# A change to a kernel

A Trainium2 kernel in Tile. Each change is traced through the code before it is run; then its result is given, and at the end why.

## The inputs

From the reference program:

~~~python
D_MODEL = 1024
BATCH = 1
SEQ = 1024
DEPTH = 2
MIX_WIDTH = D_MODEL
CONV_CH = MIX_WIDTH // 2
CONV_WIDTH = 31
SG_CH = MIX_WIDTH - CONV_CH
SG_HEADS = 4
SG_HEAD_DIM = SG_CH // SG_HEADS
SG_CHUNK = 128
IN_AB = 2 * CONV_CH + 2 * SG_CH
DIFF_HEAD_DIM = 64
DIFF_HEADS = D_MODEL // (2 * DIFF_HEAD_DIM)
Q_BLOCK = 128
N_BUCKETS = 32
MAX_DISTANCE = 128
D_FF = 4 * D_MODEL
N_EVEN = (DEPTH + 1) // 2
N_ODD = DEPTH // 2
RMS_EPS = 1e-6
LN_EPS = 1e-5
SUBLN_EPS = 1e-5
kernel_name = "hybrid_conv_gmlp_diffattn_adaln_encoder"
_drawn_inputs = setup_inputs
def setup_inputs(seed: int = 0) -> dict:
    key = jax.random.key(seed)
    ks = iter(jax.random.split(key, 40))
    nrm = lambda shape, s: jax.random.normal(next(ks), shape, jnp.float32) * s
    gain = lambda shape: 1.0 + nrm(shape, 0.02)
    D = D_MODEL
    return {
        "x": nrm((BATCH, SEQ, D), 1.0),
        "c": nrm((BATCH, D), 1.0),
        "mix_norm_g": gain((DEPTH, D)),
        "mix_mod_w": nrm((DEPTH, D, 3 * D), 0.5 * D ** -0.5),
        "mix_mod_b": nrm((DEPTH, 3 * D), 0.02),
        "ab_w_in": nrm((N_EVEN, D, IN_AB), D ** -0.5),
        "conv_w": nrm((N_EVEN, CONV_WIDTH, CONV_CH), CONV_WIDTH ** -0.5),
        "conv_b": nrm((N_EVEN, CONV_CH), 0.02),
        "conv_ln_g": gain((N_EVEN, CONV_CH)),
        "conv_ln_b": nrm((N_EVEN, CONV_CH), 0.02),
        "sg_ln_g": gain((N_EVEN, SG_CH)),
        "sg_ln_b": nrm((N_EVEN, SG_CH), 0.02),
        "sg_w": nrm((N_EVEN, SG_HEADS, SG_CHUNK, SG_CHUNK), SG_CHUNK ** -0.5),
        "sg_b": nrm((N_EVEN, SG_HEADS, SG_CHUNK), 0.02),
        "ab_w_out": nrm((N_EVEN, MIX_WIDTH, D), MIX_WIDTH ** -0.5),
        "attn_w_qkv": nrm((N_ODD, D, 3 * D), D ** -0.5),
        "lam_q1": nrm((N_ODD, DIFF_HEAD_DIM), 0.1),
        "lam_k1": nrm((N_ODD, DIFF_HEAD_DIM), 0.1),
        "lam_q2": nrm((N_ODD, DIFF_HEAD_DIM), 0.1),
        "lam_k2": nrm((N_ODD, DIFF_HEAD_DIM), 0.1),
        "subln_g": gain((N_ODD, 2 * DIFF_HEAD_DIM)),
        "attn_w_out": nrm((N_ODD, D, D), D ** -0.5),
        "rel_bias_table": nrm((N_BUCKETS, DIFF_HEADS), 0.2),
        "mlp_norm_g": gain((DEPTH, D)),
        "mlp_mod_w": nrm((DEPTH, D, 3 * D), 0.5 * D ** -0.5),
        "mlp_mod_b": nrm((DEPTH, 3 * D), 0.02),
        "mlp_w1": nrm((DEPTH, D, D_FF), D ** -0.5),
        "mlp_w2": nrm((DEPTH, D_FF, D), D_FF ** -0.5),
        "final_norm_g": gain((D,)),
    }
def setup_inputs(seed=0):
    import zlib
    import numpy as np
    out = dict(_drawn_inputs(seed))
    spreads = {}
    factors = {'mix_norm_g': 8.0,
     'conv_b': 64.0,
     'conv_ln_g': 64.0,
     'conv_ln_b': 64.0,
     'sg_ln_g': 8.0,
     'sg_ln_b': 8.0,
     'sg_b': 8.0,
     'lam_q1': 3.654,
     'lam_q2': 5.672,
     'lam_k2': 4.53,
     'subln_g': 64.0,
     'rel_bias_table': 28.517,
     'mlp_norm_g': 4.735,
     'final_norm_g': 7.55}
    for name, (base, spread) in spreads.items():
        noise = np.random.default_rng([zlib.crc32(name.encode()), seed]).standard_normal(out[name].shape)
        drawn = base * np.exp(spread * noise) if base else spread * noise
        out[name] = __import__('jax').numpy.asarray(drawn.astype(out[name].dtype))
    for name, factor in factors.items():
        out[name] = (out[name] * factor).astype(out[name].dtype)
    return out
~~~

## The kernel

This version passes the check below.

~~~python
import math
from contextlib import ExitStack
import numpy as np
import concourse.bass as bass
import concourse.tile as tile
from concourse import mybir
from concourse._compat import with_exitstack
F32 = mybir.dt.float32
F32R = mybir.dt.float32r
AF = mybir.ActivationFunctionType
ALU = mybir.AluOpType
SB = bass.MemoryType.SB
PSUM = bass.MemoryType.PSUM
DRAM = bass.MemoryType.DRAM
P = 128
D = 1024
T = 1024
KT = D // P
C = 512
NC = T // C
H = 8
FF = 4096
NBLK = 8
LAM_INIT = 0.8 - 0.6 * math.exp(-0.3)
RMS_EPS = 1e-6
LN_EPS = 1e-5
TAPS = 31
PAD = TAPS // 2
DVE_TAPS = 21
V_MIXG, V_MLPG, V_FING = 0, 16, 32
V_MODB = 40
V_CW = V_MODB + 96
V_CB = V_CW + 124
V_CLG, V_CLB = V_CB + 4, V_CB + 8
V_SLG, V_SLB = V_CB + 12, V_CB + 16
V_SUB = V_CB + 20
NV = V_SUB + 1
@with_exitstack
def trunk(ctx: ExitStack, tc: tile.TileContext, t_in, out):
    nc = tc.nc
    dve, act, pool, pe, sp = nc.vector, nc.scalar, nc.gpsimd, nc.tensor, nc.sync
    def f32(ap):
        return ap.bitcast(F32)
    def opened(**kw):
        return tc.tile_pool(reuse_waits="tile", **kw)
    const = ctx.enter_context(tc.tile_pool(name="const", bufs=1))
    dram = ctx.enter_context(tc.tile_pool(name="dram", bufs=1, space=DRAM))
    wp = ctx.enter_context(tc.tile_pool(name="wp", bufs=3))
    hp = ctx.enter_context(tc.tile_pool(name="hp", bufs=1))
    tmp = ctx.enter_context(tc.tile_pool(name="tmp", bufs=1))
    small = ctx.enter_context(tc.tile_pool(name="small", bufs=6))
    vec = const.tile([P, NV], F32, name="vec")
    mod = const.tile([P, 96], F32, name="mod")
    gA = const.tile([P, 32], F32, name="gA")
    ones = const.tile([P, P], F32, name="ones")
    ident = const.tile([P, P], F32, name="ident")
    pool.memset(ones, 1.0)
    eps_r = const.tile([P, 1], F32, name="eps_r")
    eps_l = const.tile([P, 1], F32, name="eps_l")
    pool.memset(eps_r, RMS_EPS)
    pool.memset(eps_l, LN_EPS)
    def load(dst, src):
        sp.dma_start(out=dst, in_=src)
    def prep(src):
        raw = wp.tile([P, D], F32, name="raw", tag="raw", bufs=3)
        load(raw, src)
        hi = wp.tile([P, D], F32R, name="whi", tag="whi", bufs=3)
        lo = wp.tile([P, D], F32R, name="wlo", tag="wlo", bufs=3)
        act.copy(out=hi, in_=raw)
        pool.tensor_tensor(out=lo, in0=raw, in1=f32(hi), op=ALU.subtract)
        return hi, lo
    class Stream:
        def __init__(self, srcs, ahead=2):
            self.srcs, self.ahead, self.got, self.n = srcs, ahead, {}, 0
        def get(self, i):
            while self.n < min(len(self.srcs), i + 1 + self.ahead):
                self.got[self.n] = prep(self.srcs[self.n])
                self.n += 1
            return self.got[i]
    def mm3(ps, wh, wl, ah, al, first, last):
        pe.matmul(ps, wh, ah, start=first, stop=False)
        pe.matmul(ps, wh, al, start=False, stop=False)
        pe.matmul(ps, wl, ah, start=False, stop=last)
    def kcol(k):
        return slice(k * P, (k + 1) * P)
    condp = ExitStack()
    cond = condp.enter_context(tc.tile_pool(name="cond", bufs=1, side="right"))
    cact = cond.tile([P, D], F32, name="cact")
    load(cact, bass.AP(t_in["c"].tensor, t_in["c"].offset, [[0, P], [1, D]]))
    csig = wp.tile([P, D], F32, name="raw", tag="raw", bufs=3)
    act.activation(out=csig, in_=cact, func=AF.Sigmoid)
    dve.tensor_tensor(out=cact, in0=cact, in1=csig, op=ALU.mult)
    def mod_unit(d, n, on_dve):
        raw = wp.tile([P, D], F32, name="raw", tag="raw", bufs=3)
        load(raw, t_in["modw"][d, n])
        acc = mod[:, d * 24 + n:d * 24 + n + 1]
        if on_dve:
            dve.tensor_tensor_reduce(out=raw, in0=raw, in1=cact, op0=ALU.mult, op1=ALU.add,
                                     scale=1.0, scalar=0.0, accum_out=acc)
        else:
            pool.tensor_tensor(out=raw, in0=raw, in1=cact, op=ALU.mult)
            act.activation(out=raw, in_=raw, func=AF.Copy, accum_out=acc)
    G_COL = [V_MIXG, V_MLPG, V_MIXG + 8, V_MLPG + 8]
    def mod_fin(d, n0, n1):
        cols = slice(d * 24 + n0, d * 24 + n1)
        vb = slice(V_MODB + d * 24 + n0, V_MODB + d * 24 + n1)
        dve.tensor_tensor(out=mod[:, cols], in0=mod[:, cols], in1=vec[:, vb], op=ALU.add)
        if 8 <= n0 < 16:
            a, b = n0 - 8, n1 - 8
            dve.scalar_tensor_tensor(out=gA[:, d * 8 + a:d * 8 + b], in0=mod[:, cols], scalar=1.0,
                                     in1=vec[:, G_COL[d] + a:G_COL[d] + b], op0=ALU.add, op1=ALU.mult)
    def shift(d, m):
        return mod[:, d * 24 + m:d * 24 + m + 1]
    def gate(d, m):
        return mod[:, d * 24 + 16 + m:d * 24 + 17 + m]
    def gcol(d, m):
        return gA[:, d * 8 + m:d * 8 + m + 1]
    def vcol(v):
        return vec[:, v:v + 1]
    background = []
    def bg(n=1):
        for _ in range(n):
            if background:
                background.pop(0)()
    def queue_mod(d, groups):
        for n0 in groups:
            for n in range(n0, n0 + 8):
                on_dve = n % 2 == 0 if d == 0 else False
                background.append(lambda d=d, n=n, on_dve=on_dve: mod_unit(d, n, on_dve))
            background.append(lambda d=d, n0=n0: mod_fin(d, n0, n0 + 8))
    NOSYNC = mybir.DependencyInfo(mybir.DependencyClass.NoSync, mybir.DependencyReason.DATA)
    def pin(after):
        t = act.preload_act_table_set("natural_log_exp_and_others")
        tc.add_manual_dep(t.ins, after.ins.name, NOSYNC, reason="table load")
        return t
    def rstd_of(ps, n, eps_t, width=C, after=None):
        ln = tmp.tile([P, C], F32, name="ln", tag="ln")[:, :width]
        with ExitStack() as st:
            if after is not None:
                st.enter_context(tc.issue_after(pin(after).ins))
            act.activation(out=ln, in_=ps, func=AF.Ln, scale=1.0 / n, bias=eps_t)
        r = tmp.tile([P, C], F32, name="r", tag="r", bufs=2)[:, :width]
        act.activation(out=r, in_=ln, func=AF.Exp, scale=-0.5)
        v = tmp.tile([P, C], F32, name="v", tag="ht", bufs=2)[:, :width]
        dve.tensor_scalar(out=v, in0=ps, scalar1=1.0 / n, scalar2=eps_t, op0=ALU.mult, op1=ALU.add)
        t = ln
        dve.tensor_tensor(out=t, in0=r, in1=r, op=ALU.mult)
        dve.scalar_tensor_tensor(out=t, in0=t, scalar=-0.5, in1=v, op0=ALU.mult, op1=ALU.mult)
        dve.scalar_tensor_tensor(out=r, in0=t, scalar=1.5, in1=r, op0=ALU.add, op1=ALU.mult)
        return r
    class Norm:
        def __init__(self, psum, on_pe=False):
            self.psum, self.on_pe = psum, on_pe
            self.s, self.n, self.rstd, self.last = {}, {}, {}, {}
        def add(self, c, xt, width=C):
            n = self.n[c] = self.n.get(c, 0) + 1
            sq = tmp.tile([P, C], F32, name="sq", tag="sq", bufs=2)[:, :width]
            act.activation(out=sq, in_=xt, func=AF.Square)
            if self.on_pe:
                if n == 1:
                    self.s[c] = self.psum.tile([P, C], F32, name="ps", tag="mm")
                self.last[c] = pe.matmul(self.s[c], ones, sq, start=n == 1, stop=n == KT)
            elif n == 1:
                self.s[c] = sq
            elif n == 2:
                ss = tmp.tile([P, C], F32, name="ss", tag="ss", bufs=2)[:, :width]
                dve.tensor_tensor(out=ss, in0=self.s[c], in1=sq, op=ALU.add)
                self.s[c] = ss
            else:
                dve.tensor_tensor(out=self.s[c], in0=self.s[c], in1=sq, op=ALU.add)
        def fin(self, c, width=C, pinned=False):
            if not self.on_pe:
                ps = self.psum.tile([P, C], F32, name="ps", tag="mm")[:, :width]
                self.last[c] = pe.matmul(ps, ones, self.s[c], start=True, stop=True)
                self.s[c] = ps
            self.rstd[c] = rstd_of(self.s[c], D, eps_r, width, self.last[c] if pinned else None)
        def h(self, c, m, xt, d):
            t = tmp.tile([P, C], F32, name="ht", tag="ht", bufs=2)
            dve.scalar_tensor_tensor(out=t, in0=xt, scalar=gcol(d, m), in1=self.rstd[c], op0=ALU.mult, op1=ALU.mult)
            hh = hp.tile([P, C], F32R, name="hh", tag="h", bufs=32)
            hl = hp.tile([P, C], F32R, name="hl", tag="h", bufs=32)
            act.activation(out=hh, in_=t, func=AF.Identity, bias=shift(d, m))
            dve.scalar_tensor_tensor(out=hl, in0=t, scalar=shift(d, m), in1=f32(hh), op0=ALU.add, op1=ALU.subtract)
            return hh, hl
    def split(out_h, out_l, src, lo_eng=None):
        act.copy(out=out_h, in_=src)
        (lo_eng or dve).tensor_tensor(out=out_l, in0=src, in1=f32(out_h), op=ALU.subtract)
    def open_x():
        st = ExitStack()
        xp = st.enter_context(opened(name="xp", bufs=1, side="right"))
        return st, [[xp.tile([P, C], F32, name=f"x{m}_{c}") for c in range(NC)] for m in range(KT)]
    xst, x = open_x()
    load(vec, t_in["vec"])
    for c in range(NC):
        for m in range(KT):
            load(x[m][c], t_in["xT"][m][:, c * C:(c + 1) * C])
    def upd(ps, d, m, c, xin=None):
        xo = x[m][c]
        dve.scalar_tensor_tensor(out=xo, in0=ps, scalar=gate(d, m), in1=xo if xin is None else xin,
                                 op0=ALU.mult, op1=ALU.add)
    def gemm(ps, w, acts, ks, c, first=True, last=True):
        wh, wl = w
        for k in ks:
            mm3(ps, wh[:, kcol(k)], wl[:, kcol(k)], acts[k][c][0], acts[k][c][1],
                first and k == ks[0], last and k == ks[-1])
    ks8 = list(range(KT))
    def project(psum, get_w, acts, order, d, dn, pinned=False, part=None):
        def bank():
            return psum.tile([P, C], F32, name="ps", tag="mm")
        nrm = Norm(psum)
        hn = [[None] * NC for _ in range(KT)]
        if part is None:
            first, groups = 3, ([3, 4], [5, 6, 7])
            w = [get_w(m) for m in range(first)]
            for c in range(NC):
                po = [bank() for _ in range(first)]
                for k in order:
                    for m in range(first):
                        gemm(po[m], w[m], acts, [k], c, k == order[0], k == order[-1])
                for m in range(first):
                    upd(po[m], d, m, c)
        else:
            mid, (wh, wl) = part
            first, groups = len(mid), ([4], [5, 6, 7])
            k = order[-1]
            for c in range(NC):
                for m in range(first):
                    ps = bank()
                    mm3(ps, wh[:, kcol(m)], wl[:, kcol(m)], acts[k][c][0], acts[k][c][1], True, True)
                    upd(ps, d, m, c, mid[m][c])
        for m in range(first):
            nrm.add(0, x[m][0])
        for g in groups:
            w = [get_w(m) for m in g]
            for c in range(NC):
                if g[0] == 5 and c == 1:
                    for m in range(5):
                        nrm.add(1, x[m][1])
                for m, wm in zip(g, w):
                    ps = bank()
                    gemm(ps, wm, acts, order, c)
                    upd(ps, d, m, c)
                    if c == 0 or g[0] == 5:
                        nrm.add(c, x[m][c])
                if g[0] == 5:
                    nrm.fin(c, pinned=pinned and c == 0)
                    for m in range(KT):
                        hn[m][c] = nrm.h(c, m, x[m][c], dn)
        return hn
    with opened(name="mix", bufs=1) as mp, opened(name="mixps", bufs=8, space=PSUM) as psum:
        def bank():
            return psum.tile([P, C], F32, name="ps", tag="mm")
        nrm = Norm(psum, on_pe=True)
        for c in range(NC):
            for m in range(KT):
                nrm.add(c, x[m][c])
            nrm.fin(c, pinned=c == 0)
        h = [[None] * NC for _ in range(KT)]
        def stripes(name):
            return Stream([t_in[name][i] for i in range(4)], ahead=1)
        wg = stripes("wg")
        gps = None
        for k in range(KT):
            mod_unit(0, 8 + k, k < 2 or k % 2 == 1)
            mod_unit(0, k, k < 2 or k % 2 == 0)
            if k % 2 == 0:
                wg.get(k // 2)
            mod_fin(0, 8 + k, 9 + k)
            mod_fin(0, k, k + 1)
            for c in range(NC):
                h[k][c] = nrm.h(c, k, x[k][c], 0)
            if gps is None:
                gps = [[bank() for c in range(NC)] for m in range(4)]
            wh, wl = wg.get(k // 2)
            def part(m, c, kk):
                ws = slice((kk % 2) * C + m * P, (kk % 2) * C + (m + 1) * P)
                mm3(gps[m][c], wh[:, ws], wl[:, ws], h[kk][c][0], h[kk][c][1], kk == 0, kk == KT - 1)
            if k < KT - 2:
                for c in range(NC):
                    for m in range(4):
                        part(m, c, k)
            elif k == KT - 1:
                for m in (0, 2):
                    for c in range(NC):
                        for mm in (m, m + 1):
                            part(mm, c, k - 1)
                            part(mm, c, k)
        xst.close()
        sgw = mp.tile([P, 512], F32, name="sgw")
        sgb = mp.tile([P, 4, P], F32, name="sgb")
        load(sgw, t_in["sgw"])
        load(sgb.rearrange("p a b -> p (a b)"),
             bass.AP(t_in["sgb"].tensor, t_in["sgb"].offset, [[0, P], [1, 512]]))
        load(ident, t_in["ident"])
        padded = []
        def glu(i, c, pg, pv):
            if c == 0:
                a = mp.tile([P, T + 2 * PAD], F32, name="ap", tag="ap", bufs=4)
                pool.memset(a[:, 0:PAD], 0.0)
                pool.memset(a[:, PAD + T:], 0.0)
                padded.append(a)
            sg = tmp.tile([P, C], F32, name="sg", tag="ht", bufs=2)
            act.activation(out=sg, in_=pg, func=AF.Sigmoid)
            dve.tensor_tensor(out=padded[i][:, PAD + c * C:PAD + (c + 1) * C], in0=pv, in1=sg, op=ALU.mult)
        for i in range(2):
            for c in range(NC):
                glu(i, c, gps[2 * i][c], gps[2 * i + 1][c])
        wa = Stream([t_in["wa"][j] for i in (2, 3) for j in (4 + i, i)])
        for i in (2, 3):
            wgt, wvl = wa.get(2 * i - 4), wa.get(2 * i - 3)
            for c in range(NC):
                pg, pv = bank(), bank()
                gemm(pg, wgt, h, ks8, c)
                gemm(pv, wvl, h, ks8, c)
                glu(i, c, pg, pv)
        mr = ctx.enter_context(ExitStack())
        mrp = mr.enter_context(opened(name="mixr", bufs=1, side="right"))
        wv = stripes("wv")
        vps = [bank() for _ in range(8)]
        for j in range(4):
            wh, wl = wv.get(j)
            for t in range(8):
                for k in (2 * j, 2 * j + 1):
                    hh, hl = h[k][t // 4]
                    tok = slice((t % 4) * P, (t % 4 + 1) * P)
                    wc = slice((k % 2) * C, (k % 2 + 1) * C)
                    mm3(vps[t], hh[:, tok], hl[:, tok], wh[:, wc], wl[:, wc], k == 0, k == KT - 1)
        vg = []
        mv = small.tile([P, 8, 2], F32, name="mv", tag="mv", bufs=1)
        vr = small.tile([P, 8], F32, name="vr", tag="vr", bufs=1)
        for t in range(8):
            g = mrp.tile([P, C], F32, name="vg", tag="vg", bufs=8)
            act.activation(out=g, in_=vps[t], func=AF.Gelu)
            st6 = small.tile([P, 6], F32, name="st6", tag="st6")
            dve.bn_stats(out=st6, in_=g)
            dve.bn_aggr(out=mv[:, t, :], in_=st6)
            vg.append(g)
        act.activation(out=vr, in_=mv[:, :, 1], func=AF.Ln, bias=eps_l)
        act.activation(out=vr, in_=vr, func=AF.Exp, scale=-0.5)
        vv = small.tile([P, 8], F32, name="vv", tag="vv", bufs=1)
        vt = small.tile([P, 8], F32, name="vt", tag="vt", bufs=1)
        dve.tensor_scalar(out=vv, in0=mv[:, :, 1], scalar1=LN_EPS, scalar2=-0.5, op0=ALU.add, op1=ALU.mult)
        dve.tensor_tensor(out=vt, in0=vr, in1=vr, op=ALU.mult)
        dve.tensor_tensor(out=vt, in0=vt, in1=vv, op=ALU.mult)
        dve.scalar_tensor_tensor(out=vr, in0=vt, scalar=1.5, in1=vr, op0=ALU.add, op1=ALU.mult)
        for t in range(8):
            dve.tensor_scalar(out=vg[t], in0=vg[t], scalar1=mv[:, t, 0:1], scalar2=vr[:, t:t + 1],
                              op0=ALU.subtract, op1=ALU.mult)
        ps = bank()
        pe.matmul(ps, ones, sgw, start=True, stop=True)
        for g in range(4):
            dve.scalar_tensor_tensor(out=sgb[:, g, :], in0=ps[:, g * P:(g + 1) * P], scalar=vcol(V_SLB + g),
                                     in1=sgb[:, g, :], op0=ALU.mult, op1=ALU.add)
        wu = Stream([t_in["wa"][8 + i] for i in range(4)] + [t_in["wo0"][m] for m in range(KT)], ahead=1)
        zs = []
        for g in range(4):
            w = wu.get(g)
            us = []
            for c in range(NC):
                pu = bank()
                gemm(pu, w, h, ks8, c)
                u = mrp.tile([P, C], F32, name="u", tag="u", bufs=8)
                act.activation(out=u, in_=pu, func=AF.Gelu)
                pm = bank()
                for n in range(4):
                    pe.matmul(pm[:, n * P:(n + 1) * P], vg[c * 4 + n][:, g * P:(g + 1) * P],
                              sgw[:, g * P:(g + 1) * P], start=n == 0, stop=n == 3)
                tt = tmp.tile([P, C], F32, name="tt", tag="ht", bufs=2)
                dve.scalar_tensor_tensor(
                    out=tt.rearrange("p (n q) -> p n q", q=P), in0=pm.rearrange("p (n q) -> p n q", q=P),
                    scalar=vcol(V_SLG + g), in1=sgb[:, g:g + 1, :].broadcast_to([P, 4, P]),
                    op0=ALU.mult, op1=ALU.add)
                dve.tensor_tensor(out=u, in0=u, in1=tt, op=ALU.mult)
                us.append(u)
            zs.append(us)
        z = [[None] * NC for _ in range(KT)]
        def htile():
            return (hp.tile([P, C], F32R, name="zh", tag="h", bufs=32),
                    hp.tile([P, C], F32R, name="zl", tag="h", bufs=32))
        for c in range(NC):
            for g in range(4):
                z[4 + g][c] = htile()
                split(*z[4 + g][c], zs[g][c])
        mr.close()
        xst, x = open_x()
        for c in range(NC):
            for m in range(KT):
                load(x[m][c], t_in["xT"][m][:, c * C:(c + 1) * C])
        acc = []
        for i in range(4):
            a = padded[i]
            a0 = mp.tile([P, T], F32, name="a0", tag="cv", bufs=6)
            a1 = mp.tile([P, T], F32, name="a1", tag="cv", bufs=6)
            def cw(w):
                return vcol(V_CW + w * 4 + i)
            act.activation(out=a1, in_=a[:, DVE_TAPS:DVE_TAPS + T], func=AF.Copy, scale=cw(DVE_TAPS))
            for w in range(DVE_TAPS + 1, TAPS):
                pr = mp.tile([P, T], F32, name="pr", tag="pr", bufs=2)
                act.activation(out=pr, in_=a[:, w:w + T], func=AF.Copy, scale=cw(w))
                pool.tensor_tensor(out=a1, in0=a1, in1=pr, op=ALU.add)
            dve.tensor_scalar(out=a0, in0=a[:, 0:T], scalar1=cw(0), scalar2=vcol(V_CB + i), op0=ALU.mult, op1=ALU.add)
            for w in range(1, DVE_TAPS):
                dve.scalar_tensor_tensor(out=a0, in0=a[:, w:w + T], scalar=cw(w), in1=a0, op0=ALU.mult, op1=ALU.add)
            dve.tensor_tensor(out=a0, in0=a0, in1=a1, op=ALU.add)
            acc.append(a0)
        rs = []
        for c in range(NC):
            cs = slice(c * C, (c + 1) * C)
            pmean = bank()
            for i in range(4):
                pe.matmul(pmean, ones, acc[i][:, cs], start=i == 0, stop=i == 3)
            pvar = bank()
            for i in range(4):
                y = acc[i][:, cs]
                dve.scalar_tensor_tensor(out=y, in0=pmean, scalar=-1.0 / 512, in1=y, op0=ALU.mult, op1=ALU.add)
                sq = tmp.tile([P, C], F32, name="sq", tag="sq", bufs=2)
                act.activation(out=sq, in_=y, func=AF.Square)
                last = pe.matmul(pvar, ones, sq, start=i == 0, stop=i == 3)
            rs.append(rstd_of(pvar, 512, eps_l, after=last if c == 0 else None))
        for c in range(NC):
            cs = slice(c * C, (c + 1) * C)
            for i in range(4):
                y = acc[i][:, cs]
                dve.tensor_tensor(out=y, in0=y, in1=rs[c], op=ALU.mult)
                sg = tmp.tile([P, C], F32, name="sg", tag="ht", bufs=2)
                act.activation(out=sg, in_=y, func=AF.Sigmoid, scale=vcol(V_CLG + i), bias=vcol(V_CLB + i))
                dve.tensor_scalar(out=y, in0=y, scalar1=vcol(V_CLG + i), scalar2=vcol(V_CLB + i),
                                  op0=ALU.mult, op1=ALU.add)
                dve.tensor_tensor(out=y, in0=y, in1=sg, op=ALU.mult)
                z[i][c] = htile()
                split(*z[i][c], y, pool)
        queue_mod(0, [16])
        queue_mod(1, [8, 0, 16])
        bg(100)
        wu.ahead = 0
        h = project(psum, lambda m: wu.get(4 + m), z, [4, 5, 6, 7, 0, 1, 2, 3], 0, 1, pinned=True)
        tsp = dram.tile([H, 2048], F32, name="tsp")
        tsr = [dram.tile([P, 2048], F32, name=f"tsr{j}") for j in range(2)]
        tb = small.tile([32, H], F32, name="tb", tag="tb", bufs=1)
        load(tb, t_in["tbl"])
        for j in range(4):
            js = slice(j * C, (j + 1) * C)
            oh = tmp.tile([32, C], F32, name="oh", tag="ht", bufs=2)
            load(oh, t_in["onehot"][:, js])
            ps = bank()
            pe.matmul(ps[0:H, :], tb, oh, start=True, stop=True)
            trow = tmp.tile([H, C], F32, name="trow", tag="sq", bufs=2)
            act.activation(out=trow, in_=ps[0:H, :], func=AF.Copy, scale=-1.0)
            load(tsp[:, js], trow)
        lv = tmp.tile([P, 4, 64], F32, name="lv", tag="ss", bufs=2)
        load(lv.rearrange("p a b -> p (a b)"), bass.AP(t_in["lam"].tensor, t_in["lam"].offset, [[0, P], [1, 256]]))
        ls = small.tile([P, 2], F32, name="ls", tag="ls", bufs=1)
        nlam = const.tile([P, 1], F32, name="nlam")
        for j in range(2):
            dve.tensor_tensor_reduce(out=lv[:, 2 * j, :], in0=lv[:, 2 * j, :], in1=lv[:, 2 * j + 1, :], op0=ALU.mult,
                                     op1=ALU.add, scale=1.0, scalar=0.0, accum_out=ls[:, j:j + 1])
        act.activation(out=ls, in_=ls, func=AF.Exp)
        dve.tensor_scalar(out=nlam, in0=ls[:, 1:2], scalar1=ls[:, 0:1], scalar2=-LAM_INIT, op0=ALU.subtract, op1=ALU.add)
        subg = const.tile([P, 1], F32, name="subg")
        dve.tensor_scalar(out=subg, in0=vcol(V_SUB), scalar1=1.0 - LAM_INIT, scalar2=None, op0=ALU.mult)
    def mlp(l, d, nxt):
        with opened(name="mlp", bufs=1) as mp, opened(name="mlpps", bufs=8, space=PSUM) as psum:
            def bank():
                return psum.tile([P, C], F32, name="ps", tag="mm")
            srcs = []
            for b in range(NBLK):
                srcs += [t_in["w1"][l, 4 * b + i] for i in range(4)]
                srcs += [t_in["w2"][l, b, i] for i in range(4)]
            for i in nxt.again:
                srcs.append(t_in["w2"][l, NBLK - 1, i])
            ws = Stream(srcs, ahead=1)
            nrm = Norm(psum)
            for b in range(NBLK):
                f = [[None] * NC for _ in range(4)]
                def up(i, c):
                    wh, wl = ws.get(8 * b + i)
                    ps = bank()
                    for k in range(KT):
                        mm3(ps, wh[:, kcol(k)], wl[:, kcol(k)], h[k][c][0], h[k][c][1], k == 0, k == KT - 1)
                    r = tmp.tile([P, C], F32, name="rl", tag="ht", bufs=2)
                    act.activation(out=r, in_=ps, func=AF.Relu)
                    fh = mp.tile([P, C], F32R, name="fh", tag="f", bufs=28)
                    fl = mp.tile([P, C], F32R, name="fl", tag="f", bufs=28)
                    act.activation(out=fh, in_=r, func=AF.Square)
                    dve.tensor_tensor(out=r, in0=r, in1=r, op=ALU.mult)
                    dve.tensor_tensor(out=fl, in0=r, in1=f32(fh), op=ALU.subtract)
                    f[i][c] = (fh, fl)
                if b == 0:
                    for g in ((0, 1, 2), (3,)):
                        for c in range(NC):
                            for i in g:
                                up(i, c)
                else:
                    for i in range(4):
                        for c in range(NC):
                            up(i, c)
                    bg(2)
                def down(m, c, w, half=None):
                    wh, wl = w
                    hs = slice(0, C) if half is None else slice(half * 256, half * 256 + 256)
                    ps = bank()[:, hs]
                    for k in range(4):
                        s = kcol((m % 2) * 4 + k)
                        mm3(ps, wh[:, s], wl[:, s], f[k][c][0][:, hs], f[k][c][1][:, hs], k == 0, k == 3)
                    dve.scalar_tensor_tensor(out=x[m][c][:, hs], in0=ps, scalar=gate(d, m), in1=x[m][c][:, hs],
                                             op0=ALU.mult, op1=ALU.add)
                if b < NBLK - 1:
                    for m in range(KT):
                        w = ws.get(8 * b + 4 + m // 2)
                        for c in range(NC):
                            down(m, c, w)
                        bg(1)
                else:
                    i0 = 8 * b + 4
                    for n, (sub, seq) in enumerate(nxt.parts):
                        for i in seq:
                            w = ws.get(i0 + (i if i < 7 else 5))
                            for m in (2 * (i % 4), 2 * (i % 4) + 1):
                                down(m, sub[0], w, sub[1])
                                nrm.add(sub[0] if sub[1] is None else sub, xs(m, sub), C if sub[1] is None else C // 2)
                        nxt(nrm, sub)
    queue_mod(2, [8, 0, 16])
    queue_mod(3, [8, 0, 16])
    xsp = dram.tile([KT, NC, P, C], F32, name="xsp")
    def xs(m, sub):
        t = x[m][sub[0]]
        return t if sub[1] is None else t[:, sub[1] * 256:sub[1] * 256 + 256]
    def to_attn(nrm, sub):
        c = sub[0]
        nrm.fin(c)
        if c == 0:
            bg(100)
        for m in range(KT):
            h[m][c] = nrm.h(c, m, x[m][c], 2)
            load(xsp[m, c], x[m][c])
    to_attn.parts = (((0, None), (0, 1, 2, 3)), ((1, None), (3, 2, 1, 4)))
    to_attn.again = (0,)
    mlp(0, 1, to_attn)
    xst.close()
    condp.close()
    osp = dram.tile([H, 2, P, T], F32, name="osp")
    ast = ctx.enter_context(ExitStack())
    ap = ast.enter_context(opened(name="at", bufs=1))
    with opened(name="atr", bufs=1, side="right") as apr, opened(name="atps", bufs=2, space=PSUM) as psum:
        def bank():
            return psum.tile([P, C], F32, name="ps", tag="mm", bufs=2)
        ws = Stream([t_in["wqkv"][m] for hd in range(H) for m in (8 + hd, hd, 16 + hd)], ahead=1)
        SC = -(64 ** -0.5)
        def qkv(hd):
            K = [ap.tile([P, T], F32R, name=f"K{j}", tag="K", bufs=4) for j in range(2)]
            Vh = ap.tile([P, KT, P], F32R, name="Vh", tag="V", bufs=4)
            Vl = ap.tile([P, KT, P], F32R, name="Vl", tag="V", bufs=4)
            Q = [None] * NC
            res = (K, Q, Vh, Vl)
            yield res
            for c in range(NC):
                cs = slice(c * C, (c + 1) * C)
                for which in range(3):
                    wh, wl = ws.get(3 * hd + which)
                    ps = bank()
                    for k in range(KT):
                        mm3(ps, wh[:, kcol(k)], wl[:, kcol(k)], h[k][c][0], h[k][c][1], k == 0, k == KT - 1)
                    if which == 0:
                        act.copy(out=K[0][0:64, cs], in_=ps[0:64])
                        act.copy(out=K[1][64:128, cs], in_=ps[64:128])
                        dve.tensor_tensor(out=K[0][64:128, cs], in0=ps[0:64], in1=f32(K[0][0:64, cs]), op=ALU.subtract)
                        dve.tensor_tensor(out=K[1][0:64, cs], in0=ps[64:128], in1=f32(K[1][64:128, cs]), op=ALU.subtract)
                    elif which == 1:
                        qs = [ap.tile([P, C], F32R, name="Q", tag="Q", bufs=10) for _ in range(4)]
                        Q[c] = qs
                        act.activation(out=qs[0][0:64], in_=ps[0:64], func=AF.Copy, scale=SC)
                        act.activation(out=qs[2][64:128], in_=ps[64:128], func=AF.Copy, scale=SC)
                        dve.scalar_tensor_tensor(out=qs[1][0:64], in0=ps[0:64], scalar=SC, in1=f32(qs[0][0:64]),
                                                 op0=ALU.mult, op1=ALU.subtract)
                        dve.scalar_tensor_tensor(out=qs[3][64:128], in0=ps[64:128], scalar=SC, in1=f32(qs[2][64:128]),
                                                 op0=ALU.mult, op1=ALU.subtract)
                        for q in (0, 1):
                            load(f32(qs[q][64:128]), f32(qs[q][0:64]))
                            load(f32(qs[2 + q][0:64]), f32(qs[2 + q][64:128]))
                    else:
                        vT = tmp.tile([P, C], F32, name="vT", tag="ss", bufs=2)
                        act.copy(out=vT, in_=ps)
                        pt = bank()
                        for n in range(4):
                            pe.transpose(pt[:, n * P:(n + 1) * P], vT[:, n * P:(n + 1) * P], ident)
                        vs = slice(c * 4, c * 4 + 4)
                        split(Vh[:, vs, :].rearrange("p a b -> p (a b)"), Vl[:, vs, :].rearrange("p a b -> p (a b)"), pt)
                    yield None
        def attend(hd, K, Q, Vh, Vl, fill):
            B = apr.tile([P, 1920], F32, name="B", tag="B", bufs=2)
            src, rep = tsp[hd:hd + 1, :], tsr[hd % 2]
            load(rep, bass.AP(src.tensor, src.offset, [[0, P], [1, 2048]]))
            load(B, bass.AP(rep.tensor, rep.offset + 127, [[2047, P], [1, 1920]]))
            for c in range(NC):
                osb = tmp.tile([P, C], F32, name="osb", tag="ss", bufs=2)
                for pr in range(2):
                    ATh = apr.tile([P, KT, 256], F32R, name="ATh", tag="ATh", bufs=1)
                    ATl = apr.tile([P, KT, 256], F32R, name="ATl", tag="ATl", bufs=1)
                    for u in range(2):
                        qb = c * 4 + pr * 2 + u
                        qs = slice((pr * 2 + u) * P, (pr * 2 + u + 1) * P)
                        win = B[:, 896 - P * qb:896 - P * qb + T]
                        E, s = [], small.tile([P, 2], F32, name="s", tag="s")
                        for j in range(2):
                            S = psum.tile([P, T], F32, name="S", tag="S", bufs=2)
                            for n in range(NC):
                                sl = slice(n * C, (n + 1) * C)
                                pe.matmul(S[:, sl], Q[c][2 * j][:, qs], K[j][:, sl], start=True, stop=False)
                                pe.matmul(S[:, sl], Q[c][2 * j + 1][:, qs], K[j][:, sl], start=False, stop=True)
                            L = ap.tile([P, T], F32, name="L", tag="E", bufs=4)
                            mn = small.tile([P, 1], F32, name="mn", tag="mn")
                            dve.tensor_tensor_reduce(out=L, in0=S, in1=win, op0=ALU.add, op1=ALU.min, scale=1.0,
                                                     scalar=3e38, accum_out=mn)
                            act.activation(out=L, in_=L, func=AF.Exp, bias=mn, scale=-1.0, accum_out=s[:, j:j + 1])
                            E.append(L)
                        r = small.tile([P, 2], F32, name="rs", tag="rs")
                        dve.reciprocal(out=r, in_=s)
                        dve.tensor_tensor(out=r[:, 1:2], in0=r[:, 1:2], in1=nlam, op=ALU.mult)
                        act.activation(out=E[0], in_=E[0], func=AF.Copy, scale=r[:, 0:1])
                        dve.scalar_tensor_tensor(out=E[0], in0=E[1], scalar=r[:, 1:2], in1=E[0], op0=ALU.mult, op1=ALU.add)
                        pt = psum.tile([P, KT, P], F32, name="pt", tag="T", bufs=1)
                        for k in range(KT):
                            pe.transpose(pt[:, k, :], E[0][:, kcol(k)], ident)
                        us = slice(u * P, (u + 1) * P)
                        act.copy(out=ATh[:, :, us], in_=pt)
                        dve.tensor_tensor(out=ATl[:, :, us], in0=pt, in1=f32(ATh[:, :, us]), op=ALU.subtract)
                        fill()
                    po = bank()
                    for k in range(KT):
                        pe.matmul(po[:, 0:256], Vh[:, k, :], ATh[:, k, :], start=k == 0, stop=False)
                        pe.matmul(po[:, 0:256], Vh[:, k, :], ATl[:, k, :], start=False, stop=False)
                        pe.matmul(po[:, 0:256], Vl[:, k, :], ATh[:, k, :], start=False, stop=k == KT - 1)
                    act.copy(out=osb[:, pr * 256:(pr + 1) * 256], in_=po[:, 0:256])
                sq = tmp.tile([P, C], F32, name="sq", tag="sq", bufs=2)
                act.activation(out=sq, in_=osb, func=AF.Square)
                ps = bank()
                pe.matmul(ps, ones, sq, start=True, stop=True)
                r = rstd_of(ps, P, eps_l)
                dve.scalar_tensor_tensor(out=osb, in0=osb, scalar=subg, in1=r, op0=ALU.mult, op1=ALU.mult)
                if hd == H - 1:
                    o[hd][c] = (hp.tile([P, C], F32R, name="oh", tag="h", bufs=32),
                                hp.tile([P, C], F32R, name="ol", tag="h", bufs=32))
                    split(*o[hd][c], osb)
                else:
                    oh = tmp.tile([P, C], F32R, name="oh", tag="ht", bufs=2)
                    ol = tmp.tile([P, C], F32R, name="ol", tag="ht", bufs=2)
                    split(oh, ol, osb, pool)
                    load(osp[hd, 0][:, c * C:(c + 1) * C], f32(oh))
                    load(osp[hd, 1][:, c * C:(c + 1) * C], f32(ol))
        o = [[None] * NC for _ in range(H)]
        mid = []
        def early():
            for hd in range(H - 1):
                for c in range(NC):
                    th = hp.tile([P, C], F32R, name="th", tag="h", bufs=32)
                    tl = hp.tile([P, C], F32R, name="tl", tag="h", bufs=32)
                    load(f32(th), osp[hd, 0][:, c * C:(c + 1) * C])
                    load(f32(tl), osp[hd, 1][:, c * C:(c + 1) * C])
                    o[hd][c] = (th, tl)
            for m in range(4):
                t = ap.tile([P, T], F32, name="xm", tag="K" if m < 2 else "V", bufs=4)
                for c in range(NC):
                    load(t[:, c * C:(c + 1) * C], xsp[m, c])
                mid.append([t[:, 0:C], t[:, C:T]])
            for m in range(4):
                w = wo.get(m)
                for c in range(NC):
                    ps = bank()
                    gemm(ps, w, o, ks8[:-1], c)
                    dve.scalar_tensor_tensor(out=mid[m][c], in0=ps, scalar=gate(2, m), in1=mid[m][c],
                                             op0=ALU.mult, op1=ALU.add)
                    yield None
        wo = Stream([t_in["wo1"][m] for m in range(KT)], ahead=0)
        gen = qkv(0)
        cur = next(gen)
        for _ in gen:
            pass
        for hd in range(H):
            gen = qkv(hd + 1) if hd + 1 < H else early()
            nxt = next(gen) if hd + 1 < H else None
            attend(hd, *cur, lambda: next(gen, None))
            for _ in gen:
                pass
            cur = nxt
    xst, x = open_x()
    for c in range(NC):
        for m in range(4, KT):
            load(x[m][c], xsp[m, c])
    with opened(name="wops", bufs=8, space=PSUM) as psum:
        raw = wp.tile([P, 4, P], F32, name="raw", tag="raw", bufs=3)
        for m in range(4):
            load(raw[:, m, :], t_in["wo1"][m][:, kcol(KT - 1)])
        w7h = wp.tile([P, 4 * P], F32R, name="whi", tag="whi", bufs=3)
        w7l = wp.tile([P, 4 * P], F32R, name="wlo", tag="wlo", bufs=3)
        split(w7h, w7l, raw.rearrange("p a b -> p (a b)"), pool)
        h = project(psum, wo.get, o, ks8, 2, 3, part=(mid, (w7h, w7l)))
    ast.close()
    def to_out(nrm, sub):
        c, half = sub
        key, w = (c, C) if half is None else (sub, 256)
        nrm.fin(key, w)
        t0 = c * C + (half or 0) * 256
        for m in range(KT):
            o = tmp.tile([P, C], F32, name="o", tag="ht", bufs=2)[:, :w]
            dve.scalar_tensor_tensor(out=o, in0=xs(m, sub), scalar=vcol(V_FING + m), in1=nrm.rstd[key],
                                     op0=ALU.mult, op1=ALU.mult)
            load(out[m][:, t0:t0 + w], o)
    to_out.parts = (((0, None), (0, 1, 2, 3)), ((1, 0), (3, 2, 1, 4)), ((1, 1), (4, 1, 2, 7)))
    to_out.again = (0, 3)
    mlp(1, 3, to_out)
    xst.close()
def _units(w):
    k, m = w.shape
    return w.reshape(k // 1024, 8, P, m // P, P).transpose(3, 0, 2, 1, 4).reshape(m // P, k // 1024, P, 1024)
def _cols(v):
    return v.reshape(-1, P).T
def _stripes(w):
    return w.reshape(4, 2, P, 512).transpose(0, 2, 1, 3).reshape(4, P, 1024)
def _onehot():
    r = np.arange(-(T - 1), T)
    n = np.abs(r)
    big = 7 + sum((n >= t).astype(int) for t in (8, 12, 16, 23, 32, 46, 64, 91))
    b = np.where(r > 0, 16, 0) + np.where(n < 8, n, np.minimum(big, 15))
    o = np.zeros((32, 2048), np.float32)
    o[b, np.arange(2 * T - 1)] = 1.0
    return o
def _layout(i):
    a = {k: np.asarray(v) for k, v in i.items()}
    cw = a["conv_w"][0]
    vec = [_cols(a["mix_norm_g"]), _cols(a["mlp_norm_g"]), _cols(a["final_norm_g"])]
    for l in range(2):
        vec += [_cols(a["mix_mod_b"][l]), _cols(a["mlp_mod_b"][l])]
    vec += [_cols(cw.reshape(-1)), _cols(a["conv_b"][0]), _cols(a["conv_ln_g"][0]), _cols(a["conv_ln_b"][0]),
            _cols(a["sg_ln_g"][0]), _cols(a["sg_ln_b"][0]), _cols(a["subln_g"][0])]
    w_in = a["ab_w_in"][0]
    mods = [a["mix_mod_w"][0], a["mlp_mod_w"][0], a["mix_mod_w"][1], a["mlp_mod_w"][1]]
    w2 = a["mlp_w2"].reshape(2, NBLK, 4, P, 4, 2, P)
    return {
        "xT": a["x"][0].T.reshape(KT, P, T),
        "c": a["c"],
        "modw": np.stack([m.T.reshape(24, P, D) for m in mods]),
        "vec": np.concatenate(vec, axis=1),
        "wa": _units(w_in[:, :1536])[:, 0],
        "wg": _stripes(np.concatenate([w_in[:, 512:640], w_in[:, :128], w_in[:, 640:768], w_in[:, 128:256]], axis=1)),
        "wv": _stripes(w_in[:, 1536:]),
        "wo0": _units(a["ab_w_out"][0])[:, 0],
        "wqkv": _units(a["attn_w_qkv"][0])[:, 0],
        "wo1": _units(a["attn_w_out"][0])[:, 0],
        "w1": np.stack([_units(a["mlp_w1"][l])[:, 0] for l in range(2)]),
        "w2": w2.transpose(0, 1, 4, 3, 5, 2, 6).reshape(2, NBLK, 4, P, 1024),
        "sgw": a["sg_w"][0].transpose(2, 0, 1).reshape(P, 512),
        "sgb": a["sg_b"][0].reshape(1, 512),
        "lam": np.concatenate([a["lam_q1"], a["lam_k1"], a["lam_q2"], a["lam_k2"]], axis=0).reshape(1, 256),
        "tbl": a["rel_bias_table"],
        "onehot": _onehot(),
        "ident": np.eye(P, dtype=np.float32),
    }
def kernel(**inputs):
    import concourse.bacc as _bacc
    from concourse.bass_utils import run_bass_kernel_spmd as _run
    nc = _bacc.Bacc("TRN2", target_bir_lowering=False, num_devices=1, dynamic_dma_scratch_size=1024)
    arrays, t_in = {}, {}
    for name, v in _layout(inputs).items():
        v = np.ascontiguousarray(v)
        arrays["in_" + name] = v
        t_in[name] = nc.dram_tensor("in_" + name, v.shape, mybir.dt.from_np(v.dtype), kind="ExternalInput").ap()
    out = nc.dram_tensor("out_T", (KT, P, T), F32, kind="ExternalOutput").ap()
    with tile.TileContext(nc, schedule_with_timeline_sim=True) as tc:
        trunk(tc, t_in, out)
    r = _run(nc, [arrays], core_ids=[0])
    got = r.results[0]["out_T"]
    return np.ascontiguousarray(got.reshape(D, T).T).reshape(1, T, D)
~~~

## The check

Each version is built for the chip and then run in the instruction-level simulator with its race detector on. The run must end, and the outputs must be finite and agree with the reference within bounds. A version can fail by a data race, a semaphore race, a deadlock, NaN or inf, wrong values, a read of memory that it has not written, or a refusal by the build. The simulator fills memory that was never written with NaN and refuses most reads of bytes that still belong to an earlier tile. Tile gives a tile its slot at its first write; tiles of one tag take their slots in the order in which the code first writes them, while other ready work may be reordered; a deadlock over slots is found when the kernel is built.

## Change 1, to the kernel above

~~~diff
--- before.py
+++ after.py
@@ -125,7 +125,7 @@
     def queue_mod(d, groups):
         for n0 in groups:
             for n in range(n0, n0 + 8):
-                on_dve = n % 2 == 0 if d == 0 else False
+                on_dve = n % 2 == 0 if d == 0 else d == 1
                 background.append(lambda d=d, n=n, on_dve=on_dve: mod_unit(d, n, on_dve))
             background.append(lambda d=d, n0=n0: mod_fin(d, n0, n0 + 8))
     NOSYNC = mybir.DependencyInfo(mybir.DependencyClass.NoSync, mybir.DependencyReason.DATA)
@@ -313,6 +313,30 @@
                 gemm(pg, wgt, h, ks8, c)
                 gemm(pv, wvl, h, ks8, c)
                 glu(i, c, pg, pv)
+        tsp = dram.tile([H, 2048], F32, name="tsp")
+        tsr = [dram.tile([P, 2048], F32, name=f"tsr{j}") for j in range(2)]
+        tb = small.tile([32, H], F32, name="tb", tag="tb", bufs=1)
+        load(tb, t_in["tbl"])
+        for j in range(4):
+            js = slice(j * C, (j + 1) * C)
+            oh = mp.tile([32, C], F32, name="oh", tag="oh", bufs=1)
+            load(oh, t_in["onehot"][:, js])
+            ps = bank()
+            pe.matmul(ps[0:H, :], tb, oh, start=True, stop=True)
+            trow = mp.tile([H, C], F32, name="trow", tag="oh2", bufs=1)
+            act.activation(out=trow, in_=ps[0:H, :], func=AF.Copy, scale=-1.0)
+            load(tsp[:, js], trow)
+        lv = mp.tile([P, 4, 64], F32, name="lv", tag="oh", bufs=1)
+        load(lv.rearrange("p a b -> p (a b)"), bass.AP(t_in["lam"].tensor, t_in["lam"].offset, [[0, P], [1, 256]]))
+        ls = small.tile([P, 2], F32, name="ls", tag="ls", bufs=1)
+        nlam = const.tile([P, 1], F32, name="nlam")
+        for j in range(2):
+            dve.tensor_tensor_reduce(out=lv[:, 2 * j, :], in0=lv[:, 2 * j, :], in1=lv[:, 2 * j + 1, :], op0=ALU.mult,
+                                     op1=ALU.add, scale=1.0, scalar=0.0, accum_out=ls[:, j:j + 1])
+        act.activation(out=ls, in_=ls, func=AF.Exp)
+        dve.tensor_scalar(out=nlam, in0=ls[:, 1:2], scalar1=ls[:, 0:1], scalar2=-LAM_INIT, op0=ALU.subtract, op1=ALU.add)
+        subg = const.tile([P, 1], F32, name="subg")
+        dve.tensor_scalar(out=subg, in0=vcol(V_SUB), scalar1=1.0 - LAM_INIT, scalar2=None, op0=ALU.mult)
         mr = ctx.enter_context(ExitStack())
         mrp = mr.enter_context(opened(name="mixr", bufs=1, side="right"))
         wv = stripes("wv")
@@ -351,16 +375,10 @@
         for g in range(4):
             dve.scalar_tensor_tensor(out=sgb[:, g, :], in0=ps[:, g * P:(g + 1) * P], scalar=vcol(V_SLB + g),
                                      in1=sgb[:, g, :], op0=ALU.mult, op1=ALU.add)
-        wu = Stream([t_in["wa"][8 + i] for i in range(4)] + [t_in["wo0"][m] for m in range(KT)], ahead=1)
+        wu = Stream([t_in["wa"][8 + i] for i in range(4)] + [t_in["wo0"][m] for m in (4, 5, 6, 7, 0, 1, 2, 3, 0)])
         zs = []
-        for g in range(4):
-            w = wu.get(g)
-            us = []
-            for c in range(NC):
-                pu = bank()
-                gemm(pu, w, h, ks8, c)
-                u = mrp.tile([P, C], F32, name="u", tag="u", bufs=8)
-                act.activation(out=u, in_=pu, func=AF.Gelu)
+        def gating(g):
+            for c in range(NC):
                 pm = bank()
                 for n in range(4):
                     pe.matmul(pm[:, n * P:(n + 1) * P], vg[c * 4 + n][:, g * P:(g + 1) * P],
@@ -370,9 +388,21 @@
                     out=tt.rearrange("p (n q) -> p n q", q=P), in0=pm.rearrange("p (n q) -> p n q", q=P),
                     scalar=vcol(V_SLG + g), in1=sgb[:, g:g + 1, :].broadcast_to([P, 4, P]),
                     op0=ALU.mult, op1=ALU.add)
-                dve.tensor_tensor(out=u, in0=u, in1=tt, op=ALU.mult)
+                dve.tensor_tensor(out=zs[g][c], in0=zs[g][c], in1=tt, op=ALU.mult)
+        for g in range(4):
+            w = wu.get(g)
+            us = []
+            for c in range(NC):
+                pu = bank()
+                gemm(pu, w, h, ks8, c)
+                u = mrp.tile([P, C], F32, name="u", tag="u", bufs=8)
+                act.activation(out=u, in_=pu, func=AF.Gelu)
                 us.append(u)
             zs.append(us)
+            if g > 1:
+                gating(g - 2)
+        gating(2)
+        gating(3)
         z = [[None] * NC for _ in range(KT)]
         def htile():
             return (hp.tile([P, C], F32R, name="zh", tag="h", bufs=32),
@@ -386,6 +416,17 @@
         for c in range(NC):
             for m in range(KT):
                 load(x[m][c], t_in["xT"][m][:, c * C:(c + 1) * C])
+        nrm = Norm(psum)
+        def project_half(half, c, i):
+            w = wu.get(4 + 4 * (1 - half) + i)
+            for m in (2 * (i % 4), 2 * (i % 4) + 1):
+                ps = bank()
+                for k in range(4):
+                    ws = kcol((m % 2) * 4 + k)
+                    mm3(ps, w[0][:, ws], w[1][:, ws], *z[4 * half + k][c], k == 0, k == 3)
+                upd(ps, 0, m, c)
+                if half == 0:
+                    nrm.add(c, x[m][c])
         acc = []
         for i in range(4):
             a = padded[i]
@@ -403,6 +444,11 @@
                 dve.scalar_tensor_tensor(out=a0, in0=a[:, w:w + T], scalar=cw(w), in1=a0, op0=ALU.mult, op1=ALU.add)
             dve.tensor_tensor(out=a0, in0=a0, in1=a1, op=ALU.add)
             acc.append(a0)
+        queue_mod(0, [16])
+        bg(100)
+        for i in range(4):
+            for c in range(NC):
+                project_half(1, c, i)
         rs = []
         for c in range(NC):
             cs = slice(c * C, (c + 1) * C)
@@ -428,36 +474,16 @@
                                   op0=ALU.mult, op1=ALU.add)
                 dve.tensor_tensor(out=y, in0=y, in1=sg, op=ALU.mult)
                 z[i][c] = htile()
-                split(*z[i][c], y, pool)
-        queue_mod(0, [16])
+                split(*z[i][c], y)
         queue_mod(1, [8, 0, 16])
-        bg(100)
-        wu.ahead = 0
-        h = project(psum, lambda m: wu.get(4 + m), z, [4, 5, 6, 7, 0, 1, 2, 3], 0, 1, pinned=True)
-        tsp = dram.tile([H, 2048], F32, name="tsp")
-        tsr = [dram.tile([P, 2048], F32, name=f"tsr{j}") for j in range(2)]
-        tb = small.tile([32, H], F32, name="tb", tag="tb", bufs=1)
-        load(tb, t_in["tbl"])
-        for j in range(4):
-            js = slice(j * C, (j + 1) * C)
-            oh = tmp.tile([32, C], F32, name="oh", tag="ht", bufs=2)
-            load(oh, t_in["onehot"][:, js])
-            ps = bank()
-            pe.matmul(ps[0:H, :], tb, oh, start=True, stop=True)
-            trow = tmp.tile([H, C], F32, name="trow", tag="sq", bufs=2)
-            act.activation(out=trow, in_=ps[0:H, :], func=AF.Copy, scale=-1.0)
-            load(tsp[:, js], trow)
-        lv = tmp.tile([P, 4, 64], F32, name="lv", tag="ss", bufs=2)
-        load(lv.rearrange("p a b -> p (a b)"), bass.AP(t_in["lam"].tensor, t_in["lam"].offset, [[0, P], [1, 256]]))
-        ls = small.tile([P, 2], F32, name="ls", tag="ls", bufs=1)
-        nlam = const.tile([P, 1], F32, name="nlam")
-        for j in range(2):
-            dve.tensor_tensor_reduce(out=lv[:, 2 * j, :], in0=lv[:, 2 * j, :], in1=lv[:, 2 * j + 1, :], op0=ALU.mult,
-                                     op1=ALU.add, scale=1.0, scalar=0.0, accum_out=ls[:, j:j + 1])
-        act.activation(out=ls, in_=ls, func=AF.Exp)
-        dve.tensor_scalar(out=nlam, in0=ls[:, 1:2], scalar1=ls[:, 0:1], scalar2=-LAM_INIT, op0=ALU.subtract, op1=ALU.add)
-        subg = const.tile([P, 1], F32, name="subg")
-        dve.tensor_scalar(out=subg, in0=vcol(V_SUB), scalar1=1.0 - LAM_INIT, scalar2=None, op0=ALU.mult)
+        bg(18)
+        h = [[None] * NC for _ in range(KT)]
+        for c, seq in ((0, (0, 1, 2, 3)), (1, (3, 2, 1, 4))):
+            for i in seq:
+                project_half(0, c, i)
+            nrm.fin(c, pinned=c == 0)
+            for m in range(KT):
+                h[m][c] = nrm.h(c, m, x[m][c], 1)
     def mlp(l, d, nxt):
         with opened(name="mlp", bufs=1) as mp, opened(name="mlpps", bufs=8, space=PSUM) as psum:
             def bank():
@@ -735,6 +761,7 @@
     w_in = a["ab_w_in"][0]
     mods = [a["mix_mod_w"][0], a["mlp_mod_w"][0], a["mix_mod_w"][1], a["mlp_mod_w"][1]]
     w2 = a["mlp_w2"].reshape(2, NBLK, 4, P, 4, 2, P)
+    wo0 = a["ab_w_out"][0].reshape(2, 4, P, 4, 2, P)
     return {
         "xT": a["x"][0].T.reshape(KT, P, T),
         "c": a["c"],
@@ -743,7 +770,7 @@
         "wa": _units(w_in[:, :1536])[:, 0],
         "wg": _stripes(np.concatenate([w_in[:, 512:640], w_in[:, :128], w_in[:, 640:768], w_in[:, 128:256]], axis=1)),
         "wv": _stripes(w_in[:, 1536:]),
-        "wo0": _units(a["ab_w_out"][0])[:, 0],
+        "wo0": wo0.transpose(0, 3, 2, 4, 1, 5).reshape(8, P, 1024),
         "wqkv": _units(a["attn_w_qkv"][0])[:, 0],
         "wo1": _units(a["attn_w_out"][0])[:, 0],
         "w1": np.stack([_units(a["mlp_w1"][l])[:, 0] for l in range(2)]),
~~~

### Trace

1. Hunks in order.
 - `queue_mod`: `on_dve` becomes true for every unit of d = 1. This touches `raw`, `cact` and `mod`.
 - The `tsp`/`tb`/`lv`/`nlam`/`subg` block moves to just after the last `glu`. `oh` and `lv` share tag "oh" and `trow` has tag "oh2", both in `mp` with bufs=1.
 - `wu` now lists 4 `wa` units and `wo0` units 4,5,6,7,0,1,2,3,0, with ahead 2.
 - `gating(g)` is split out and runs two groups late.
 - `nrm = Norm(psum)` and `project_half` are added.
 - `queue_mod(0, [16])`, `bg(100)` and `project_half(1, c, i)` now follow the conv taps.
 - `split(*z[i][c], y)` uses the DVE. `project` is replaced by `bg(18)`, two halves of `project_half(0, ...)`, `fin` and `h`.
 - The host layout of `wo0` changes.

2. Moved table block. `oh` has one slot: `load(oh)`, the matmul, then the next trip's load waits for that matmul. `trow` likewise waits for its store. `lv` takes the "oh" slot after trip 3. `bank()` can be met because the eight `gps` banks are read by `glu` for i = 0, 1, and the later pairs are read too. `vec` is loaded before `vcol(V_SUB)`. Both columns of `ls` are written by `accum_out` before the Exp. `tsp`, `tsr`, `nlam` and `subg` keep their names and are first read in `attend`. Closed.

3. Space in the mix block, roughly:
 - `hp` 64 KiB; `wp` 36; `tmp` ln 2 + r 4 + ht 4 + sq 4 + ss 4 = 18; `cond` 4; `x` 32.
 - `mix`: sgw 2, sgb 2, ap 4 × 4216 B (about 16.5), cv 24, pr 8, plus the new 4, about 57.
 - const and small, about 3.
 The sum is about 214 KiB. The unchanged attention end holds `at` 16+16+20+16 = 68, `xp` 32, and the same 64+36+18+3, about 221 KiB, and builds. The growth fits.

4. `wo0` layout. `reshape(2, 4, P, 4, 2, P)` has axes half, k, row, pair, parity, column. The transpose gives unit half·4 + pair, then row, with free order (parity, k, column). The kernel reads `kcol((m % 2) * 4 + k)` and contracts with `z[4 * half + k][c]`. Half 1 takes `wu` 4..7, which are units 4..7. Half 0 takes 8..11, units 0..3. i = 4 takes 12, unit 0, and m = 0, 1. The values agree.

5. Does `wu` deadlock on three slots? At `get(10)` (c = 0, i = 2) ahead 2 already prepares 12, while 9, 10 and 11 still have readers in c = 1 (order 11, 10, 9, 12). The write of `whi` for 12 waits for a release. The first comes when 11 is done at c = 1, i = 3. Nothing on the way to that needs 12: the half-0 matmuls of c = 0, `fin(0)`, and c = 1 with 11 are all ready work that can be scheduled around the waiting copy. Raw 12 holds one of three raw slots meanwhile, and the 16 mod units were written before it. Later `mlp` units come behind 12. No cycle is formed.

6. Gating order. `zs[g]` is appended before `gating(g - 2)`: g = 2 runs 0, g = 3 runs 1, then 2 and 3. Each `u` is one of eight slots and eight are made. `gating` reads `sgb` and `vg` written above it. z[4..7] are split after all four gatings. Closed.

7. h slots, 32 in tag "h". z[4..7] use 16 after the old h is read by the last `pu`, and z[0..3] use the other 16. The 16 new tiles for c = 0 can take the slots of z[4..7], released after the half-1 matmuls. The c = 1 tiles take those of half 0. `sq` has two slots, and n = 2 frees the first two. `ss` has one tile per c, two slots. Closed.

8. Modulation writes before reads, d = 0: `queue_mod(0, [16])` puts 8 units and one fin, and `bg(100)` runs all nine before `project_half(1, ...)` reads `gate(0, m)`, columns 16..23. Written in time.

9. Modulation for d = 1. `queue_mod(1, [8, 0, 16])` appends 3 × 9 = 27 items. `bg(18)` pops group 8 (8 units, fin) and group 0 (8 units, fin). So `gcol(1, m)` and `shift(1, m)` are ready for `nrm.h(c, m, x[m][c], 1)`. Nine items stay: units 16..23, which write `mod` columns 40..47, and `mod_fin(1, 16, 24)`. The removed code ran `bg(100)` here. Who writes columns 40..47 before their first read?

10. After `bg(18)` the only code before `mlp(0, 1, to_attn)` is `queue_mod(2, ...)` and `queue_mod(3, ...)`, which only append. In `mlp` at b = 0 the branch `if b == 0:` runs `up` with no `bg`; `bg(2)` stands under `else`. Then, for m = 0, `down(0, 0, w)` and `down(0, 1, w)` read `scalar=gate(d, m)` = `mod[:, 40:41]`, and only afterwards does `bg(1)` trace `mod_unit(1, 16, True)`.

11. Further trips: m = 1 reads column 41 before the second `bg(1)` traces unit 17; m = 7 reads column 47 after only units 16..22. The eighth `bg(1)` traces unit 23. `mod_fin` comes with the `bg(2)` of b = 1. So every gate column in b = 0 is read before any write to it.

12. Can the scheduler repair that? Dependencies follow the traced order: a write traced after a read becomes write-after-read, so the unit waits for `down`. The `mod` tile already has its slot from its other columns, so the slot rule does not stop the build. It sits in `const` with bufs=1, no earlier tile of the kernel owned its bytes, and no memset covers it. Columns 40..47 therefore still hold the simulator's fill, NaN.

13. Consequence: `x[m][c] = ps * NaN + x[m][c]` is NaN in all partitions for m = 0 at b = 0. It stays in x through the remaining blocks, `Norm` and the output.

14. The remaining new operands: `split(..., y)` on the DVE subtracts SBUF from SBUF and writes F32R, as the default path does elsewhere. `tensor_tensor_reduce` for d = 1 reads `raw` and `cact`, and `condp` closes only after `mlp(0, ...)`. `upd` has one PSUM input and no second. Closed.

15. Forecast: space, slots, layout and the moved block hold. The certain fault on every schedule is `bg(18)` leaving the gate group of d = 1 untraced while b = 0 of the first MLP reads `gate(1, m)`. The bytes belong to a live tile and hold the NaN fill, so the expected form is NaN appearing at the first `down`, rather than a refusal over another tile's data.

Verdict before the run: it produces NaN or inf (chance of passing: 3 in 100).

### Result

The version read memory that it had not written, or went out of bounds.

~~~text
RuntimeError: Attempt to read data for sbuf tensor mod_73 (id: 7) accessed memory that's uninitialized
~~~

## Trying a fix

Steps 9 to 12 found this fault: the uninitialized sbuf tensor `mod_73` (id 7) is `mod`, read through `gate(1, m)`. The message prints no columns. A repair must trace the nine remaining items before `mlp(0, 1, to_attn)`; after the `h` loop keeps them deferred.

~~~diff
--- before.py
+++ after.py
@@ -485,4 +485,5 @@
             for m in range(KT):
                 h[m][c] = nrm.h(c, m, x[m][c], 1)
+        bg(9)
     def mlp(l, d, nxt):
         with opened(name="mlp", bufs=1) as mp, opened(name="mlpps", bufs=8, space=PSUM) as psum:
~~~

The 27 items of d = 1 are now drained as 18 plus 9, so columns 40 to 47 are written and finished before the first `down` reads them. No tile is added. The eight units take `raw` slots behind unit 12, whose `raw` holds one of three until 11 is released; two remain. The queues of d = 2 and 3 still drain at `bg(100)` in `to_attn`. A hidden race is the remaining, smaller risk. Chance of passing: 88 in 100.

The patched version passed the check.

The run confirms that `bg(9)` cures the fault; the patched version was not run on a chip. It gives up leaving the last group to `mlp`. "A repair must trace the nine remaining items before `mlp(0, 1, to_attn)`" is too strict: the `b == 0` branch, after `up`, would serve. "still drain at `bg(100)` in `to_attn`" is false: those 54 items run out in b = 5, by 48 pops through b = 4 and six more.

## Why change 1 failed

The deciding rule follows from how dependencies are traced: for the bytes that it reads, an instruction depends only on writes that stand before it in traced order, so a queued item that fills bytes must be popped before the code that reads them. A write traced later has to follow the read. The original kernel has the same loop in `mlp`; there `bg(100)`, after both `queue_mod` calls, emptied the queue before `project`. A chip would be harmed too: the first MLP block would be scaled by whatever those bytes hold (not run).

The trace in hindsight. The cause was right; the form of failure given in step 15 was not. Step 9 raised the question with its count of items, and steps 10 and 11 decided it.
Step 15, "NaN appearing at the first `down`, rather than a refusal over another tile's data": the simulator refused the read of `mod` as uninitialized, so step 13's spread through x was never reached.
Step 10, "the only code before `mlp(0, 1, to_attn)`" is two `queue_mod` calls: half 0 of the projection, `fin`, `h`, the `xsp` tile and the `to_attn` definitions also stand there. None of them calls `bg` before `mlp` starts (the `bg(100)` in the body of `to_attn` runs only in its last block), so the finding holds.
Step 5 leaned on a guess about the scheduler. The patched version keeps those `wu` requests and passes, which settles that doubt about slots.

To carry over. When a change replaces a full drain of deferred work by a counted one, count the queued items, and for each one left over compare where it is traced with the first read of what it writes.
